# A change to a kernel

A Trainium2 kernel in raw Bass. Each change is traced through the code before it is run; then its result is given, and at the end why.

## The inputs

From the reference program:

~~~python
D_MODEL = 1024
BATCH = 1
SEQ = 512
DEPTH = 1
DEC_BATCH = 8
DEC_SEQ = 1
PAST_LEN = 4096
PAGE_SIZE = 128
HEAD_DIM = 64
W_MIX = D_MODEL
W_ATT = W_MIX // 2
W_MLSTM = W_MIX - W_ATT
H_ATT = W_ATT // HEAD_DIM
H_MLSTM = W_MLSTM // HEAD_DIM
DILATIONS = ((128, 1), (512, 4), (2048, 16))
MAX_WINDOW = 2048
ATT_BLOCK = 128
ROPE_THETA = 10000.0
CONV_W = 4
MLSTM_CHUNK = 64
PEER_HEADS = 8
PEER_NKEYS = 128
PEER_EXPERTS = PEER_NKEYS * PEER_NKEYS
PEER_DKEY = 256
PEER_TOPK = 16
PEER_BLOCK = 256
PROJ_SIZES = (W_ATT, W_ATT, W_ATT, 2 * W_MLSTM, W_MLSTM, 2 * H_MLSTM, W_MLSTM)
PROJ = sum(PROJ_SIZES)
EPS = 1e-6
NEG = -1e30
kernel_name = 'hymba_dilated_mlstm_peer_step'
_drawn_inputs = setup_inputs
def setup_inputs(seed: int = 0) -> dict:
    key = jax.random.key(seed)
    ks = jax.random.split(key, 24)
    f32 = jnp.float32
    def nrm(k, shape, scale):
        return scale * jax.random.normal(k, shape, f32)
    wb = min(MAX_WINDOW, PAST_LEN)
    forget_bias = jnp.linspace(3.0, 6.0, H_MLSTM, dtype=f32)
    b_gates = jnp.concatenate([nrm(ks[8], (DEPTH, H_MLSTM), 0.1),
                               forget_bias[None, :] + nrm(ks[9], (DEPTH, H_MLSTM), 0.1)], axis=-1)
    return {
        'x_prompt': nrm(ks[0], (BATCH, SEQ, D_MODEL), 1.0),
        'x_sample': nrm(ks[1], (DEC_BATCH, DEC_SEQ, D_MODEL), 1.0),
        'cache_attn_k': nrm(ks[2], (DEPTH, DEC_BATCH, wb, H_ATT, HEAD_DIM), 1.0),
        'cache_attn_v': nrm(ks[3], (DEPTH, DEC_BATCH, wb, H_ATT, HEAD_DIM), 1.0),
        'state_mlstm_C': nrm(ks[4], (DEPTH, DEC_BATCH, H_MLSTM, HEAD_DIM, HEAD_DIM), 0.1),
        'state_mlstm_n': nrm(ks[5], (DEPTH, DEC_BATCH, H_MLSTM, HEAD_DIM), 0.1),
        'state_mlstm_m': nrm(ks[6], (DEPTH, DEC_BATCH, H_MLSTM), 0.5),
        'state_mlstm_conv': nrm(ks[7], (DEPTH, DEC_BATCH, CONV_W - 1, 2 * W_MLSTM), 1.0),
        'norm1_g': 1.0 + nrm(ks[10], (DEPTH, D_MODEL), 0.02),
        'w_in': nrm(ks[11], (DEPTH, D_MODEL, PROJ), D_MODEL ** -0.5),
        'att_qnorm_g': 1.0 + nrm(ks[12], (DEPTH, HEAD_DIM), 0.02),
        'att_knorm_g': 1.0 + nrm(ks[13], (DEPTH, HEAD_DIM), 0.02),
        'b_gates': b_gates,
        'mlstm_conv_w': nrm(ks[14], (DEPTH, CONV_W, 2 * W_MLSTM), CONV_W ** -0.5),
        'mlstm_conv_b': nrm(ks[15], (DEPTH, 2 * W_MLSTM), 0.02),
        'mlstm_norm_g': 1.0 + nrm(ks[16], (DEPTH, W_MLSTM), 0.02),
        'w_out': nrm(ks[17], (DEPTH, W_MIX, D_MODEL), W_MIX ** -0.5),
        'norm2_g': 1.0 + nrm(ks[18], (DEPTH, D_MODEL), 0.02),
        'peer_w_query': nrm(ks[19], (DEPTH, D_MODEL, PEER_HEADS * PEER_DKEY), D_MODEL ** -0.5),
        'peer_qnorm_g': 1.0 + nrm(ks[20], (DEPTH, PEER_DKEY), 0.02),
        'peer_subkeys': nrm(ks[21], (DEPTH, PEER_HEADS, 2, PEER_NKEYS, PEER_DKEY // 2), (PEER_DKEY // 2) ** -0.5),
        'peer_u': nrm(ks[22], (DEPTH, PEER_EXPERTS, D_MODEL), D_MODEL ** -0.5),
        'peer_v': nrm(ks[23], (DEPTH, PEER_EXPERTS, D_MODEL), PEER_HEADS ** -0.5),
    }
def setup_inputs(seed=0):
    import zlib
    import numpy as np
    out = dict(_drawn_inputs(seed))
    spreads = {}
    factors = {'att_qnorm_g': 7.507,
     'att_knorm_g': 2.824,
     'mlstm_norm_g': 2.905,
     'norm2_g': 3.147,
     'peer_qnorm_g': 3.573}
    for name, (base, spread) in spreads.items():
        noise = np.random.default_rng([zlib.crc32(name.encode()), seed]).standard_normal(out[name].shape)
        drawn = base * np.exp(spread * noise) if base else spread * noise
        out[name] = jnp.asarray(drawn.astype(out[name].dtype))
    for name, factor in factors.items():
        out[name] = (out[name] * factor).astype(out[name].dtype)
    return out
~~~

## The kernel

This version passes the check below. Parts that the changes do not touch are left out, as marked.

~~~python
import math
import concourse.bass as bass
from concourse import mybir
F32 = mybir.dt.float32
BF16 = mybir.dt.bfloat16
U32 = mybir.dt.uint32
ALU = mybir.AluOpType
ACT = mybir.ActivationFunctionType
AX = mybir.AxisListType
P = 128
D = 1024
KT = D // P
SEQ = 512
DB = 8
NT = SEQ + DB
HALF = NT // 2
NPT = SEQ // P
NTT = NPT + 1
H = 8
DH = 64
WID = H * DH
CW = 4
TOPK = 16
NKEYS = 128
EPS = 1e-6
NEG = -1e30
LOWEST = -3.0e38
# ... lines 28 to 32 left out
GATED = SEQ - P
EXTRA = 8
DENSE = GATED - EXTRA
NBLK = GATED // TB
QUADS = TB // 4
# ... lines 38 to 41 left out
NSC = 16
TROWS = 10
# ... lines 44 to 49 left out
KEPT = EXTRA + P + DB
# ... lines 51 to 59 left out
COLT = 32
# ... lines 61 to 79 left out
    return P if i < NPT else DB
def queries_before(h):
# ... lines 82 to 96 stand in the diff
    u += [("mo", 0), ("sS",), ("mo", 1), ("sP",), ("mo", 2), ("mo", 3), ("S", *att[0]), ("S", *att[1])]
    for n in range(0, len(att), 2):
# ... lines 99 to 109 stand in the diff
        for g, a in queries_before(h):
            u += [("wq", 2 * g + a, f) for f in range(2)]
# ... lines 112 to 118 left out
def trunk_and_peer(nc, I, O):
# ... lines 120 to 129 left out
    def claim(eng, key):
        n = place[key]
        if n >= RING:
            eng.wait_ge(free[n % RING], n // RING)
        return bank[n % RING]
    def made(ins, key):
        ins.then_inc(full[place[key] % RING], 1)
    def arrived(eng, key):
        n = place[key]
        eng.wait_ge(full[n % RING], n // RING + 1)
        return bank[n % RING]
    def release(ins, key):
        ins.then_inc(free[place[key] % RING], 1)
    def emptied(eng, key):
        n = place[key]
        eng.wait_ge(free[n % RING], n // RING + 1)
    base = (nc.sbuf_base + 63) // 64 * 64
    def put(name, shape, dt, off):
        return nc.alloc_sbuf_tensor_at(name, shape, dt, offset=off)
    HT = KT * NT * 4
    a0 = base
    xT = put("xT", [P, KT, NT], F32, a0)
    hs0 = a0 + HT
    h_hi = put("h_hi", [P, KT, NT], BF16, hs0)
# ... lines 154 to 159 stand in the diff
    s_lists = put("s_lists", [DB * H, 3, TOPK], F32, c0 + 4352)
    s_vrow, s_arow, s_gate = s_lists[:, 0, :].bitcast(U32), s_lists[:, 1, :].bitcast(U32), s_lists[:, 2, :]
    s_tmp = put("s_tmp", [DB * H, 2, TOPK], F32, c0 + 4672)
# ... lines 163 to 166 left out
    t_dots, t_wts = [put(n, [P, TSLOTS], F32, c0 + 4928 + 4 * TSLOTS * (3 + k)) for k, n in enumerate(["t_dots", "t_wts"])]
    t_who = put("t_who", [P, 1], F32, c0 + 4928 + 20 * TSLOTS)
    xsel = put("xsel", [P, EXTRA], F32, c0 + 8064)
# ... lines 170 to 175 stand in the diff
    Pd = put("Pd", [DB, H], F32, c0 + 7712)
    k0 = c0 + 4 * NT * 4
    const = put("const", [P, C_END], F32, k0)
    par = put("par", [P, P_END], F32, k0 + C_END * 4)
    s_acc = put("s_acc", [P, D], F32, k0 + (C_END + P_END) * 4)
    ones = put("ones", [P, P], F32, k0 + (C_END + P_END + 1024) * 4)
# ... lines 182 to 187 stand in the diff
    column = const[:, C_COL:C_END].rearrange("p (b c) -> p b c", c=DB)
    maskt = const[:, C_MASK:C_MASK + SEQ]
# ... lines 190 to 199 left out
    nM = [put(f"nM{h}", [P, SEQ], F32, B0 + 8320 + 2048 * h if h < 4 else hs0 + 2048 * (h - 4)) for h in range(H)]
    C0 = B0 + HT
    sqT = put("sqT", [P, KT, NT], F32, C0)
    mqkT = put("mqkT", [P, KT, NT], F32, C0)
    hraw = put("hraw", [P, NTT, WID], F32, C0)
    ht = put("ht", [P, WID], F32, C0 + 12288)
# ... lines 206 to 211 left out
    qkT = put("qkT", [P, KT, NT], F32, D0)
    mixM = put("mixM", [P, 4, NT], F32, D0 + HT // 2)
    E0 = D0 + HT
# ... lines 215 to 219 left out
    ktok = put("ktok", [P, NPT, WID], F32, E0 + 10240)
    dm = [put(f"dm{b}", [P, NPT, P], F32, at) for b, at in enumerate((C0 + 10240, E0 + 18432))]
    F0 = E0 + 20480
    zv = put("zv", [P, NTT, WID], F32, F0)
    Cst = put("Cst", [DH + 1, H, DH], F32, F0 + 4096)
    sgo = put("sgo", [P, NTT, WID], F32, F0 + 10240)
    skT = put("skT", [P, 2 * H, P], F32, F0 + 10240)
    mv1 = put("mv1", [P, NTT, H, DH + 1], F32, F0 + 20480)
    G0 = F0 + 20480 + 10400
    Sb = [put(f"Sb{b}", [P, SEQ], F32, G0 + 2048 * b) for b in range(3)]
    Pb = [put(f"Pb{b}", [P, SEQ], F32, G0 + 6144 + 2048 * b) for b in range(3)]
    PTb = [put(f"PTb{b}", [P, NPT, P], F32, G0 + 12288 + 2048 * b) for b in range(3)]
    negmask = put("negmask", [P, SEQ], F32, G0 + 18432)
    rt = put("rt", [P, WID], F32, G0 + 12288)
# ... lines 234 to 243 stand in the diff
    sml = put("sml", [P, 512], F32, G0 + 16384)
    rstd2 = put("rstd2", [P, NT], F32, G0)
    W0 = G0 + 20480
# ... lines 247 to 250 left out
    X0 = W0 + 32768
    wg = put("wg", [P, KT, 16], F32, X0)
# ... lines 253 to 259 stand in the diff
    CI = [put(f"CI{b}", [P, TOPK], U32, E0 + 768 + 64 * b) for b in range(2)]
    abu = put("abu", [P, 2, TOPK], U32, E0 + 896)
# ... lines 262 to 317 left out
    ybank = [pa[:, m, :] for m in range(KT)]
    d_qk = nc.dram_tensor("d_qk", (2, DB, WID), F32).ap()
# ... lines 320 to 325 stand in the diff
    d_gate = nc.dram_tensor("d_gate", (NBLK, P, NKEYS, TB), F32).ap()
    d_act = nc.dram_tensor("d_act", (NG, P, GC, GATED), F32).ap()
    d_w = nc.dram_tensor("d_w", (NG, P, 2 * GC * GATED), BF16).ap()
    d_acts = nc.dram_tensor("d_acts", (NKEYS * P * KEPT, 1), F32).ap()
# ... lines 330 to 336 left out
    dve, act_o, pool_o = sems("dve_order act_order pool_order")
    ones_set, sq_done, h_done, head_squares, ax_done, ln_done, lf_done, m_done, enm_done = sems(
        "ones_set sq_done h_done head_squares ax_done ln_done lf_done m_done enm_done")
    conv_done, silu_done, kscaled, conv_out = sems("conv_done silu_done kscaled conv_out")
    rope_done, new_done, kp_out, vp_out, m_out = sems("rope_done new_done kp_out vp_out m_out")
    att_exp, att_inv, att_pv, att_out = sems(
        "att_exp att_inverse att_pv att_out")
    ml_diag, ml_exp, ml_wk, ml_norm = sems("ml_diag ml_exp ml_wk ml_norm")
    q_in = [sem(f"query_row_in{b}") for b in range(3)]
    n_in = [sem(f"row_maxima_in{half}") for half in range(2)]
    wa_made, wa_added = sems("attention_out_made attention_out_added")
    scr_g, scr_qk, scr_v = sems("scr_g scr_qk scr_v")
    sml_in, ss_in, h4_in, c_in = sems("sml_in ss_in h4_in c_in")
# ... lines 350 to 372 left out
    GAINS = NPT
# ... lines 374 to 379 left out
        def __call__(self, ins, signal=None):
# ... lines 381 to 384 left out
        def release(self, ins, key):
            release(ins, key)
            emptied(self.eng, key)
    ATT = [(i, h) for i in range(NPT) for h in range(H)]
    UNITS = [(h, i, P) for h in range(H) for i in range(NPT)] + [(H, NPT, DB * H)]
    TILE = [(P, H * TOPK)] * NPT + [(DB * H, TOPK)]
# ... lines 391 to 404 left out
    with nc.allow_non_contiguous_dma(reason="a few hundred small elements of the decode batch"), block as blk:
        @blk.sync
        def _(sp):
# ... lines 408 to 431 left out
            def load_query(b):
                sp.dma_start(qrow[b % 3][:, :], d_q[b].partition_broadcast(P)).then_inc(q_in[b % 3], 16)
# ... lines 434 to 437 left out
            sp.wait_ge(conv_done, 8)
            sp.wait_ge(conv_out, CONV_OUT)
# ... lines 440 to 446 stand in the diff
                load_cache(m)
                if m == 5:
                    load_weights(6)
            sp.wait_ge(ms_made, 1)
            sp.dma_start(d_h, sml[:, 170:202]).then_inc(par_in, 16)
# ... lines 452 to 458 left out
            sp.wait_ge(n_in[0], 64)
            for n in range(7, len(WGROUPS)):
                load_weights(n)
                if n == 9:
                    sp.dma_start(skT[:, :, :], I["sk"]).then_inc(const_in, 16)
# ... lines 464 to 467 left out
            def store_activations(g):
                sp.wait_ge(a_gelu, GC * (g + 1))
                if g < EARLY:
                    sp.dma_start(d_act[g], act_f[g % 2][:, :, 0:GATED]).then_inc(a_stored[g % 2], 16)
                kept = d_acts[GC * P * KEPT * g:GC * P * KEPT * (g + 1), :].rearrange("(c p b) o -> p c (b o)", p=P, b=KEPT)
                sp.dma_start(kept, act_f[g % 2][:, :, DENSE:NT]).then_inc(as_stored[g % 2], 16)
# ... lines 474 to 556 left out
        def _(pool):
# ... lines 558 to 563 left out
            pool.dma_start(O["convs"][:, :, 2, :], mqkT[:, :, SEQ:NT]).then_inc(conv_out, 16)
            pool.dma_start(O["convp"], mqkT[:, :, SEQ - 3:SEQ]).then_inc(conv_out, 16)
            pool.wait_ge(lf_done, 1)
            pool.dma_start(d_g[0].rearrange("b h -> h b"), ig[:, SEQ:NT]).then_inc(scr_g, 16)
            pool.dma_start(d_g[1].rearrange("b h -> h b"), lf[:, SEQ:NT]).then_inc(scr_g, 16)
            pool.wait_ge(m_done, 1)
            pool.dma_start(O["mp"], mrow[:, SEQ - 1:SEQ]).then_inc(m_out, 16)
            pool.wait_ge(h_done, KT)
            pool.dma_start(Cs[:, :, :], I["C0"]).then_inc(c_in, 16)
# ... lines 573 to 585 stand in the diff
            pool.dma_start(d_new, st[0:DB, 184:192]).then_inc(scr_v, 16)
            pool.wait_ge(scr_g, 32)
# ... lines 588 to 609 left out
            pool.dma_start(O["ks"], zk[0:DB, NPT, :]).then_inc(kp_out, 16)
# ... lines 611 to 617 left out
            for i in range(GAINS):
                emptied(pool, ("mo", i))
                pool.tensor_tensor(sgo[:, i, :], sgo[:, i, :], par[:, P_GM:P_GM + WID], ALU.mult).then_inc(pool_o, 1)
            def load_maxima(h):
                pool.dma_start(nM[h][:, :], d_n[h].partition_broadcast(P)).then_inc(n_in[h // 4], 16)
            def diagonal(h):
                pool.wait_ge(n_in[h // 4], 64)
                if h >= 2:
# ... lines 626 to 651 stand in the diff
                pool.wait_ge(sq2_done, m + 1)
                if m > 1:
                    pool.wait_ge(pool_o, GAINS + m - 1)
                pool.tensor_tensor(sq2sum[:, :], sq2sum[:, :] if m > 1 else sq2T[:, 0, :], sq2T[:, m, :], ALU.add
                                   ).then_inc(pool_o, 1)
# ... lines 657 to 662 left out
            for u, (h, i, r) in enumerate(UNITS):
                P4 = lambda x: x.then_inc(pool_o, 1)
                pool.wait_ge(one_hot, u + 1)
                P4(pool.tensor_copy(ixf[0:r, :, :], ixs[u % 4][0:r, :, :]))
                pool.wait_ge(pool_o, SQUARES + 5 * u + 1)
                P4(pool.tensor_tensor(picked[0:r], eq[u % 2][0:r], ixf[0:r, :, :].unsqueeze(3).to_broadcast(
                    [r, 2, TOPK, TOPK]), ALU.mult))
                for n, (src, dst) in enumerate(((picked, fold8), (fold8, fold4), (fold4, fold2))):
                    w = 8 >> n
                    pool.wait_ge(pool_o, SQUARES + 5 * u + 2 + n)
                    P4(pool.tensor_tensor(dst[0:r], src[0:r, :, 0:w, :], src[0:r, :, w:2 * w, :], ALU.add))
                pool.wait_ge(pool_o, SQUARES + 5 * u + 5)
# ... lines 675 to 680 left out
            for half in range(HALVES):
                for h in range(H):
                    at = EXTRA * (H * half + h)
# ... lines 684 to 712 left out
        def _(act):
            A = act.activation
            def copy(key, dst, src):
                release(A(dst, src, ACT.Copy), key)
            act.wait_ge(par_in, 16)
            for k in range(KT):
                act.wait_ge(x_in[k // 2], 16)
                A(hT[:, k, :], xT[:, k, :], ACT.Copy, scale=par[:, P_G1 + k:P_G1 + k + 1]).then_inc(h_done, 1)
            act.wait_ge(ax_done, 1)
            A(lfm[:, :], ax[:, :], ACT.Exp, scale=-1.0).then_inc(act_o, 1)
            act.wait_ge(act_o, 1)
            A(lfm[:, :], lfm[:, :], ACT.Ln, bias=1.0).then_inc(ln_done, 1)
# ... lines 725 to 733 left out
            for c in range(8):
                act.wait_ge(conv_done, c + 1)
# ... lines 736 to 741 stand in the diff
                release(A(zv[:, i, :], bk[:, :], ACT.Copy, scale=token_rms[:, i:i + 1]), ("v", i))
            def mlstm_v(i):
                bk = arrived(act, ("mv", i))
                release(A(mv1[:, i, :, 0:DH], bk[:, :].rearrange("p (h d) -> p h d", h=H), ACT.Copy,
                          scale=token_rms[:, i:i + 1]), ("mv", i))
# ... lines 747 to 752 left out
            release(A(mv1[0:DB, NPT, :, 0:DH], bk[COLT:COLT + DB, :].rearrange("p (h d) -> p h d", h=H), ACT.Copy,
                      scale=token_rms[0:DB, NPT:NTT]), ("vm8",))
            act.wait_ge(conv_out, CONV_OUT)
# ... lines 756 to 765 stand in the diff
                release(A(kT[:, :, i * P:(i + 1) * P], bk[:, :].rearrange("p (c t) -> p c t", c=4), ACT.Copy), ("kT", i))
            for i in range(NPT):
# ... lines 768 to 770 left out
            A(sml[:, 166:169], sml[:, 163:166], ACT.Exp).then_inc(ms_exp, 1)
            output_gate(0)
            act.wait_ge(s_neg, 1)
            A(SS[:, :], SS[:, :], ACT.Exp, bias=st[0:64, 141:142], accum_out=st[0:64, 142:143]).then_inc(s_exp, 1)
            for i in range(1, NPT):
                output_gate(i)
            def attended(i):
                act.wait_ge(att_pv, H // 2 * (i + 1))
                if i == 0:
# ... lines 780 to 805 stand in the diff
                A(Pb[n % 3][:, 0:(i + 1) * P], Sb[n % 3][:, 0:(i + 1) * P], ACT.Exp, scale=-1.0,
                  bias=st[:, 312 + n % 3:313 + n % 3],
                  accum_out=st[:, 20 + n % 16:21 + n % 16]).then_inc(att_exp, 1)
                if h == 3 and i >= 1:
                    attended(i - 1)
                if n - 2 in TURNED:
                    key = TURNED[n - 2]
                    bk = arrived(act, key)
                    if key[0] == "kt":
# ... lines 815 to 849 stand in the diff
                copy(("mM", i), mixM[:, :, i * P:i * P + r],
                     bk[:, 0:4 * r].rearrange("p (c t) -> p c t", c=4))
# ... lines 852 to 889 left out
            def evacuate(q):
# ... lines 891 to 894 left out
                at = 4 * (q % QUADS)
# ... lines 896 to 956 left out
        def _(v):
            do = Ordered(v, dve)
            tt, ts, stt = v.tensor_tensor, v.tensor_scalar, v.scalar_tensor_tensor
# ... lines 960 to 989 left out
            for n, dst in enumerate((ig, fx)):
                for f in range(2):
                    at = COLT * (2 * n + f)
                    t = slice(f * HALF, (f + 1) * HALF)
                    ins = tt(dst[:, t], bk[at:at + H, 0:HALF], rstd[at:at + H, t], ALU.mult)
# ... lines 995 to 1001 left out
            def decay_scans():
                v.wait_ge(ln_done, 1)
                do(tt(lf[:, :], fx[:, :], lfm[:, :], ALU.subtract), lf_done)
                do(v.tensor_tensor_scan(cumB[:, 0:SEQ], ones_row[:, :], lf[:, 0:SEQ], 0.0, ALU.mult, ALU.add))
                do(tt(arow[:, :], ig[:, 0:SEQ], cumB[:, 0:SEQ], ALU.subtract))
# ... lines 1007 to 1012 stand in the diff
                      par[:, P_CW:P_CW + 32].rearrange("p (c w) -> p c w", w=4)[:, :, j:j + 1].to_broadcast([P, KT, DB]),
# ... lines 1014 to 1138 left out
            def inverse_sum(n):
                v.wait_ge(att_exp, n + 1)
                v.reciprocal(st[:, 36 + n % 4:37 + n % 4], st[:, 20 + n % 16:21 + n % 16]).then_inc(att_inv, 1)
            def inverse_diagonal(n):
# ... lines 1143 to 1145 left out
                tt(inv_sum[n % 4][:, :], ident, st[:, 36 + n % 4:37 + n % 4].to_broadcast([P, P]), ALU.mult).then_inc(att_inv, 1)
# ... lines 1147 to 1150 left out
            for n, (i, h) in enumerate(ATT):
# ... lines 1152 to 1163 left out
                if n == 3 * DB + 1:
                    v.wait_ge(v_used, DB)
                    for g in range(3):
# ... lines 1167 to 1222 stand in the diff
            do(ts(nv, nv, 1.0 / DH, EPS, ALU.mult, ALU.add))
            add_attention_out(KT - 2, [1])
            inv_sqrt(ny, nv, na)
            for i in range(NTT):
                r = rows(i)
                h3 = hraw[0:r, i, :].rearrange("p (h d) -> p h d", h=H)
                ins = tt(h3, h3, ny[0:r, i * H:(i + 1) * H].unsqueeze(2).to_broadcast([r, H, DH]), ALU.mult)
                if i < NPT:
                    ins.then_inc(ml_norm, 1)
                else:
                    do(ins)
                    tt(hraw[0:r, i, :], hraw[0:r, i, :], sgo[0:r, i, :], ALU.mult).then_inc(ml_norm, 1)
# ... lines 1235 to 1265 left out
            at = {}
# ... lines 1267 to 1579 left out
        def _(pe):
            def product(dst, pairs, key=None, each=None):
                for n, (l, r) in enumerate(pairs):
                    if each:
                        pe.wait_ge(each, n + 1)
                    mm = pe.matmul(dst, l, r, start=(n == 0), stop=(n == len(pairs) - 1))
                if key:
                    made(mm, key)
                return mm
            def turn(dst, src, n):
                return pe.transpose(dst, src, ident[0:n, 0:n])
# ... lines 1591 to 1601 left out
            for k in range(KT):
                pe.wait_ge(h_done, k + 1)
                for n in range(2):
                    for f in range(2):
                        at = COLT * (2 * n + f)
# ... lines 1607 to 1641 left out
            pe.wait_ge(kscaled, 4)
            for n, key in enumerate((("sq",), ("sk",))):
                bk = claim(pe, key)
# ... lines 1645 to 1650 stand in the diff
                    pe.wait_ge(rope_done, 2 * NTT)
                for g, z in (("qT", zq), ("kT", zk)):
# ... lines 1653 to 1668 left out
            def decode_values(b):
                pe.wait_ge(v_weighted, b + 1)
                w = weights_arrived(pe, "mo")
                pe.matmul(dacc[3 * COLT:3 * COLT + DB, :], hT[:, b, SEQ:NT], w[:, b, :], start=(b == 0), stop=(b == DB - 1),
                          skip_group_check=True)
# ... lines 1674 to 1682 left out
            def scores(n):
                for i, h in ATT[n:n + 2]:
                    bk = claim(pe, ("S", i, h))
                    ps = slice(64 * (h % 2), 64 * (h % 2) + 64)
                    product(bk[:, 0:(i + 1) * P], [(qT[ps, i, h // 2, :], kT[ps, h // 2, 0:(i + 1) * P])],
                            ("S", i, h))
            def values(n):
# ... lines 1690 to 1692 left out
                if h == 0 and i >= 2:
                    pe.wait_ge(att_out, i - 1)
# ... lines 1695 to 1699 left out
            def turned(key):
                bk = claim(pe, key)
# ... lines 1702 to 1712 stand in the diff
                        mm = turn(bk[:, c * DB:(c + 1) * DB], dtok[:, c * P:(c + 1) * P], DB)
                made(mm, key)
# ... lines 1715 to 1723 left out
            for n, (i, h) in enumerate(ATT):
# ... lines 1725 to 1733 left out
                if n % 2 == 0 and n >= 2:
                    values(n - 2)
# ... lines 1736 to 1752 stand in the diff
                    if m >= 1:
# ... lines 1754 to 1792 stand in the diff
                pe.wait_ge(ml_norm, i + 1)
                for c in range(4):
# ... lines 1795 to 1931 left out
    for at, fn in ((C_COS, np.cos), (C_SIN, np.sin)):
# ... lines 1933 to 1941 left out
def kernel(x_prompt, x_sample, cache_attn_k, cache_attn_v, state_mlstm_C, state_mlstm_n, state_mlstm_m,
# ... lines 1943 to 1948 left out
    A = np.ascontiguousarray
# ... lines 1950 to 1954 left out
    at = dict(q=0, k=WID, v=2 * WID, mqk0=3 * WID, mqk1=4 * WID, mv=5 * WID, mo=6 * WID + 16)
# ... lines 1956 to 1977 left out
    ins = dict(
        const=const, par=par, sel=sel,
        xT=A(by_part(x_all.T)),
        wg=A(by_part(w[:, 6 * WID:6 * WID + 16])),
        w=A(np.stack([by_part(g) for g in groups])),
        cst=A(np.asarray(state_mlstm_conv)[0].reshape(DB, 3, KT, P).transpose(3, 2, 1, 0)),
        ck=A(np.asarray(cache_attn_k)[0].reshape(DB, NCACHE, WID)),
        cv=A(np.asarray(cache_attn_v)[0].reshape(DB, NCACHE, WID)),
        C0=A(np.asarray(state_mlstm_C)[0].reshape(P, 32, DH)),
        sk=A(np.asarray(peer_subkeys)[0].reshape(2 * H, NKEYS, P).transpose(2, 0, 1)),
# ... lines 1988 to 2012 left out
~~~

## The check

Each version is built for the chip and then run in the instruction-level simulator with its race detector on. The run must end, and the outputs must be finite and agree with the reference within bounds. A version can fail by a data race, a semaphore race, a deadlock, NaN or inf, wrong values, a read of memory that it has not written, or a refusal by the build. The simulator fills memory that was never written with NaN and refuses most reads of bytes that still belong to an earlier tile.

## Change 1, to the kernel above

~~~diff
--- before.py
+++ after.py
@@ -82,15 +82,15 @@
     if h == 0:
         return [(0, 0), (0, 1)]
     return ([(1, 0)] if h == 1 else []) + [(h, 1)] + ([(h + 1, 0)] if h + 1 < H else [])
-DECAYED = {28: (0, [0]), 29: (0, [1]), 30: (1, [0]), 31: (1, [1])}
+DECAYED = {28: 0, 30: 1}
 DECODED = {1: 2, 4: 3, 13: 4, 16: 5, 19: 6, 22: 7}
-TURNED = {8: ("kt", 0), 12: ("kt", 1), 16: ("kt", 2), 20: ("kt", 3), 24: ("aT",), 26: ("mA",)}
+TURNED = {8: ("kt", 0), 12: ("kt", 1), 16: ("kt", 2), 20: ("kt", 3), 26: ("mA",)}
 def psum_plan():
     u = [("n1", f) for f in range(2)]
     u += [("gg",)]
     u += [("mqk", c, f) for c in range(8) for f in range(2)] + [("rt",)]
     u += [("q", i) for i in range(NPT)] + [("qk8",)] + [(g, i) for g in ("k", "v") for i in range(NPT)]
-    u += [("vm8",), ("sq",), ("sk",)]
+    u += [("vm8",), ("sq",), ("sk",), ("aT",)]
     for i in range(NPT):
         u += [("mv", i), ("qT", i), ("kT", i)]
     att = [(i, h) for i in range(NPT) for h in range(H)]
@@ -99,11 +99,12 @@
         u += [("S", *at) for at in att[n + 2:n + 4]] + [("PT", *at) for at in att[n:n + 2]]
         if n in TURNED:
             u += [TURNED[n]]
-    pair = lambda h: [("ST", h + x, k) for k in range(3) for x in range(2)]
-    u += pair(0)
-    for h in range(0, H, 2):
-        u += [("NC", h), ("NC", h + 1)]
-        u += pair(h + 2) if h + 2 < H else []
+    diagonal = lambda pair: [("ST", 2 * pair + x) for x in range(2)]
+    u += [("CC", 0), ("CC", 1)] + diagonal(0) + [("CC", 2), ("CC", 3)]
+    for pair in range(H // 2):
+        u += diagonal(pair + 1) if pair + 1 < H // 2 else []
+        u += [("NC", 2 * pair + x) for x in range(2)]
+    u += [("CT",)]
     u += [("mM", i) for i in range(NTT)]
     u += [("wo", m, f) for m in range(8) for f in range(2)]
     for h in range(H):
@@ -154,6 +155,8 @@
     h_lo = put("h_lo", [P, KT, NT], BF16, hs0 + HT // 2)
     ig, fx, lf, ax, lfm, cumB, nrow, mrow = [put(n, [H, NT], F32, hs0 + 2080 * k) for k, n in enumerate(
         ["ig", "fx", "lf", "ax", "lfm", "cumB", "nrow", "mrow"])]
+    since, until = [put(n, [H, w], F32, hs0 + 2080 * 3 + at) for n, w, at in (("since", GATED, 0), ("until", SEQ, 4 * GATED))]
+    rates = put("rates", [H, GATED + SEQ], F32, hs0 + 2080 * 3)
     c0 = hs0 + HT
     tables = put("tables", [P, 4, GATED], BF16, c0)
     s_int = put("s_int", [DB * H, 3, TOPK], U32, c0 + 4160)
@@ -170,6 +173,7 @@
     ones_row = put("ones_row", [H, SEQ], F32, c0)
     arow = put("arow", [H, SEQ], F32, c0 + 2048)
     enm = put("enm", [H, SEQ], F32, c0 + 4096)
+    carried = put("carried", [P, H // 2, GATED], F32, c0)
     sSc = put("sSc", [P, 3, DB, H], F32, c0 + 6144)
     PTs = put("PTs", [P, 192], F32, c0 + 6912)
     dP = put("dP", [64, H], F32, c0 + 7680)
@@ -182,6 +186,7 @@
     st = put("stats", [P, 384], F32, k0 + (C_END + P_END + 1024 + 128) * 4)
     e0 = k0 + (C_END + P_END + 1024 + 128 + 384) * 4
     token_eps, token_rms, token_eps1 = st[:, 328:333], st[:, 333:338], st[:, 338:343]
+    final = st[:, 343:375]
     nv, na, ny = st[:, 192:232], st[:, 232:272], st[:, 272:312]
     ident = const[:, C_IDENT:C_IDENT + P]
     iota = const[:, C_IOTA:C_IOTA + P]
@@ -234,10 +239,10 @@
     rt2 = put("rt2", [P, WID], F32, G0 + 14336)
     rstd = put("rstd", [P, NT], F32, G0 + 16384)
     msq, mtmp = [put(n, [P, NT], F32, G0 + 8192 + 2080 * k) for k, n in enumerate(["msq", "mtmp"])]
-    OJ = [0, 512, 896, 1152]
-    Dm = [put(f"Dm{b}", [P, 1280], F32, (C0 if b < 2 else G0) + 5120 * (b % 2)) for b in range(4)]
-    decays = lambda h: Dm[h if h < 2 else 2 + h % 2]
-    sdm = [put(f"sdm{b}", [P, 1280], F32, G0 + 10240 + 5120 * b) for b in range(2)]
+    Dd = [put(f"Dd{h}", [P, NPT, P], F32, (C0 if h < 4 else G0) + 2048 * (h % 4)) for h in range(H)]
+    sdm = [put(f"sdm{b}", [P, NPT, P], F32, G0 + 8192 + 2048 * b) for b in range(4)]
+    qs = [put(f"qs{b}", [P, GATED], F32, G0 + 16384 + 1536 * b) for b in range(2)]
+    Cc = put("Cc", [P, NPT, H // 2, DH + 1], F32, E0)
     Cs = put("Cs", [P, 32, DH], F32, G0)
     Ct = put("Ct", [P, 32, DH], F32, G0 + 8192)
     kprod = put("kprod", [P, 3, WID], F32, G0 + 8192)
@@ -253,7 +258,6 @@
     cst = put("cst", [P, KT, 3, DB], F32, X0 + 512)
     convt = put("convt", [P, KT, 3, DB], F32, X0 + 1280)
     inv_sum = [put(f"inv_sum{b}", [P, P], F32, X0 + 512 * b) for b in range(4)]
-    wk = [put(f"wk{b}", [P, NPT, DH], F32, X0 + 1024 * b) for b in range(2)]
     assert X0 + 2048 <= nc.sbuf_usable_end, (X0 + 2048 - nc.sbuf_usable_end)
     vals = [put(f"vals{b}", [P, 2, TOPK], F32, E0 + 128 * b) for b in range(2)]
     ixs = [put(f"ixs{b}", [P, 2, TOPK], U32, E0 + 256 + 128 * b) for b in range(4)]
@@ -320,6 +324,7 @@
     d_v = nc.dram_tensor("d_v", (DB, WID), F32).ap()
     d_q = nc.dram_tensor("d_q", (DB, WID), F32).ap()
     d_n = nc.dram_tensor("d_n", (H, SEQ), F32).ap()
+    d_since = nc.dram_tensor("d_since", (H, GATED), F32).ap()
     d_g = nc.dram_tensor("d_g", (2, DB, H), F32).ap()
     d_new = nc.dram_tensor("d_new", (DB, H), F32).ap()
     d_h = nc.dram_tensor("d_h", (P, 32), F32).ap()
@@ -440,7 +445,7 @@
             for m in range(3):
                 load_cache(m)
             load_weights(5)
-            sp.wait_ge(scr_g, 64)
+            sp.wait_ge(scr_g, 80)
             for m in range(3):
                 load_query(m)
             for m in range(3, DB + 4):
@@ -573,13 +578,20 @@
             pool.wait_ge(m_done, 2)
             pool.wait_ge(scr_g, 32)
             pool.dma_start(d_n, nrow[:, 0:SEQ]).then_inc(scr_g, 16)
-            pool.wait_ge(scr_g, 48)
+            pool.wait_ge(enm_done, 2)
+            pool.dma_start(d_since, since[:, :]).then_inc(scr_g, 16)
+            pool.wait_ge(scr_g, 64)
             pool.wait_ge(rope_done, NTT)
             pool.dma_start(d_q, zq[0:DB, NPT, :]).then_inc(scr_g, 16)
             emptied(pool, ("sq",))
             emptied(pool, ("sk",))
             for t in range(2):
                 pool.dma_start(d_qk[t], qks[t][:, :]).then_inc(scr_qk, 16)
+            pool.wait_ge(c_in, 16)
+            emptied(pool, ("aT",))
+            for x in range(2):
+                pool.dma_start(carried[DH * x:DH * (x + 1), :, :], d_since.rearrange("(p x) t -> x p t", x=2)[x]
+                               .partition_broadcast(DH)).then_inc(c_in, 16)
             emptied(pool, ("vm8",))
             pool.dma_start(d_v.rearrange("b (h d) -> b h d", h=H), mv1[0:DB, NPT, :, 0:DH]).then_inc(scr_v, 16)
             pool.wait_ge(new_done, 1)
@@ -626,26 +638,27 @@
                     pool.wait_ge(ml_exp, h - 1)
                 pool.tensor_tensor(dm[h % 2][:, :, :], nM[h][:, :].rearrange("p (j t) -> p j t", j=NPT),
                                    causal.unsqueeze(1).to_broadcast([P, NPT, P]), ALU.add).then_inc(ml_diag, 1)
+            def weigh_keys(j):
+                emptied(pool, ("kt", j))
+                keys = ktok[:, j, :].rearrange("p (h d) -> p h d", h=H)
+                pool.tensor_tensor(keys, keys, final[:, j * H:(j + 1) * H].unsqueeze(2).to_broadcast([P, H, DH]), ALU.mult
+                                   ).then_inc(ml_wk, 1)
             pool.wait_ge(par_in, 32)
             pool.wait_ge(v_used, DB)
             for h in range(4):
                 load_maxima(h)
+            pool.dma_start(hraw[0:DB, NPT, :], d_h.rearrange("(b x) v -> b x v", b=DB)).then_inc(h4_in, 16)
             pool.wait_ge(kp_out, KP_OUT)
             diagonal(0)
             diagonal(1)
+            for j in range(NPT):
+                weigh_keys(j)
             emptied(pool, ("S", *ATT[-1]))
             for h in range(4, H):
                 load_maxima(h)
-            diagonal(2)
-            diagonal(3)
-            pool.wait_ge(ml_wk, 2 * NPT)
-            for k in range(3):
-                emptied(pool, ("ST", 1, k))
-            pool.dma_start(hraw[0:DB, NPT, :], d_h.rearrange("(b x) v -> b x v", b=DB)).then_inc(h4_in, 16)
-            for h in range(4, H):
+            for h in range(2, H):
                 diagonal(h)
-            for h in range(H):
-                emptied(pool, ("NC", h))
+            emptied(pool, ("CT",))
             pool.dma_start(O["Cp"].rearrange("h v k -> v h k"), Cst[0:DH, :, :]).then_inc(Cp_out, 16)
             pool.dma_start(O["np"], Cst[DH:DH + 1, :, :]).then_inc(Cp_out, 16)
             for m in range(1, KT):
@@ -736,6 +749,8 @@
                 A(qkT[:, c, :], qkT[:, c, :], ACT.Silu).then_inc(silu_done, 1)
             act.wait_ge(m_done, 1)
             A(enm[:, :], mrow[:, 0:SEQ], ACT.Exp, scale=-1.0).then_inc(enm_done, 1)
+            act.wait_ge(m_done, 3)
+            A(rates[:, :], rates[:, :], ACT.Exp).then_inc(enm_done, 1)
             emptied(act, ("rt",))
             for i in range(NPT):
                 bk = arrived(act, ("v", i))
@@ -756,10 +771,13 @@
             for n, key in enumerate((("sq",), ("sk",))):
                 bk = arrived(act, key)
                 copy(key, qks[n][:, :], bk[0:DB, :])
+            bk = arrived(act, ("aT",))
+            A(st[:, 48:112], bk[:, 0:64], ACT.Copy)
+            copy(("aT",), final, bk[:, 64:96])
             def turned_tile(i):
                 if i == 0:
                     act.wait_ge(m_done, 1)
-                    act.wait_ge(scr_g, 32)
+                    act.wait_ge(scr_g, 64)
                 bk = arrived(act, ("qT", i))
                 release(A(qT[:, i, :, :], bk[:, :].rearrange("p (c t) -> p c t", c=4), ACT.Copy, scale=-1.0), ("qT", i))
                 bk = arrived(act, ("kT", i))
@@ -780,26 +798,15 @@
                     act.wait_ge(v_used, NPT)
                 A(mixA[:, :, i * P:(i + 1) * P], acc[i % 2][:, :].rearrange("p (c t) -> p c t", c=4), ACT.Copy
                   ).then_inc(att_out, 1)
-            def decay(h, parts=range(2)):
-                act.wait_ge(n_in[h // 4], 64)
+            def decay(h):
                 emptied(act, ("aT",))
-                if h >= 4:
-                    act.wait_ge(ml_wk, NPT * (h - 1))
-                    for k in range(3):
-                        emptied(act, ("ST", h - 2, k))
-                if 0 in parts:
-                    for j in range(NPT - 1):
-                        A(decays(h)[:, OJ[j] + P:OJ[j] + (NPT - j) * P], nM[h][:, (j + 1) * P:SEQ], ACT.Exp,
-                          bias=st[:, 48 + j * H + h:49 + j * H + h])
-                if 1 in parts:
-                    act.wait_ge(ml_diag, h + 1)
-                    for j in range(NPT):
-                        ins = A(decays(h)[:, OJ[j]:OJ[j] + P], dm[h % 2][:, j, :], ACT.Exp,
-                                bias=st[:, 48 + j * H + h:49 + j * H + h])
-                    ins.then_inc(ml_exp, 1)
+                act.wait_ge(ml_diag, h + 1)
+                for j in range(NPT):
+                    ins = A(Dd[h][:, j, :], dm[h % 2][:, j, :], ACT.Exp, bias=st[:, 48 + j * H + h:49 + j * H + h])
+                ins.then_inc(ml_exp, 1)
             for n, (i, h) in enumerate(ATT):
                 if n in DECAYED:
-                    decay(*DECAYED[n])
+                    decay(DECAYED[n])
                 emptied(act, ("S", i, h))
                 if n >= 3:
                     arrived(act, ("PT", *ATT[n - 3]))
@@ -815,35 +822,20 @@
                         if key[1] == 0:
                             act.wait_ge(kp_out, KP_OUT)
                         copy(key, ktok[:, key[1], :], bk[:, :])
-                    elif key[0] == "aT":
-                        copy(key, st[:, 48:112], bk[:, 0:64])
                     else:
                         copy(key, mixA[:, :, SEQ:NT], bk[:, 0:4 * DB].rearrange("p (c t) -> p c t", c=4))
+            decay(2)
             attended(NPT - 1)
             act.wait_ge(vp_out, VP_OUT)
-            emptied(act, ("aT",))
             act.wait_ge(att_out, NPT)
-            def keys_decayed(h):
-                b = h % 2
-                act.wait_ge(ml_exp, h + 1)
-                if h >= 2:
-                    arrived(act, ("NC", h - 2))
-                for j in range(NPT):
-                    last = OJ[j] + (NPT - j) * P - 1
-                    now = decays(h)[:, last:last + 1]
-                    if h == 0:
-                        emptied(act, ("kt", j))
-                    A(wk[b][:, j, :], ktok[:, j, h * DH:(h + 1) * DH], ACT.Copy, scale=now).then_inc(ml_wk, 1)
-            keys_decayed(0)
-            for h in range(H):
-                if h + 1 < H:
-                    keys_decayed(h + 1)
-                if h + 2 < H:
-                    decay(h + 2)
-                if h == 3:
+            for h in range(3, H):
+                decay(h)
+                if h == 4:
                     act.wait_ge(v_used, DB)
                     A(sgo[0:DB, NPT, :], dacc[3 * COLT:3 * COLT + DB, :], ACT.Sigmoid, scale=token_rms[0:DB, NPT:NTT]
                       ).then_inc(act_o, 1)
+            bk = arrived(act, ("CT",))
+            copy(("CT",), Cst[:, :, :].rearrange("p h k -> p (h k)"), bk[0:DH + 1, :])
             for i in range(NTT):
                 r = rows(i)
                 bk = arrived(act, ("mM", i))
@@ -1007,6 +999,12 @@
                 do(v.tensor_tensor_scan(nrow[:, 0:SEQ], ones_row[:, :], arow[:, :], 0.0, ALU.mult, ALU.max))
                 do(tt(mrow[:, 0:SEQ], cumB[:, 0:SEQ], nrow[:, 0:SEQ], ALU.add), m_done)
                 do(ts(nrow[:, 0:SEQ], nrow[:, 0:SEQ], -1.0, None, ALU.mult), m_done)
+                blocks = lambda x: x.rearrange("p (j t) -> p j t", t=P)
+                ends = nrow[:, P - 1:SEQ:P]
+                do(tt(blocks(since[:, :]), blocks(nrow[:, P:SEQ]), ends[:, 0:NPT - 1].unsqueeze(2).to_broadcast(
+                    [H, NPT - 1, P]), ALU.subtract))
+                do(tt(blocks(until[:, :]), blocks(arow[:, :]), ends.unsqueeze(2).to_broadcast([H, NPT, P]), ALU.add),
+                   m_done)
             v.wait_ge(cst_in, 16)
             for j in range(CW - 1):
                 do(tt(convt[:, :, j, :], cst[:, :, j, :],
@@ -1167,56 +1165,72 @@
                         do(tt(dtok[:, :], dtok[:, :], dacc[COLT * g:COLT * g + DB, :], ALU.add),
                            new_done if g == 2 else None)
             v.wait_ge(conv_out, CONV_OUT)
-            def scores_decayed(h):
-                for x in range(2):
-                    v.wait_ge(ml_exp, h + x + 1)
-                    if h >= 2:
-                        arrived(v, ("NC", h + x - 2))
-                for k, js in enumerate(((0,), (1, 3), (2,))):
-                    for x in range(2):
-                        bk = arrived(v, ("ST", h + x, k))
-                        for j in js:
-                            w, at = (NPT - j) * P, 3 * P if j == 3 else 0
-                            ins = tt(sdm[x][:, OJ[j]:OJ[j] + w], bk[:, at:at + w], decays(h + x)[:, OJ[j]:OJ[j] + w], ALU.mult)
-                            if j == js[-1]:
-                                release(ins, ("ST", h + x, k))
+            def states(j):
+                bk = arrived(v, ("CC", j))
+                new = bk[:, 0:(H // 2) * (DH + 1)].rearrange("p (c d) -> p c d", c=H // 2)
+                if j == 0:
+                    do.release(v.tensor_copy(Cc[:, 0, :, :], new), ("CC", 0))
+                else:
+                    kept = carried[:, :, j * P - 1:j * P].to_broadcast([P, H // 2, DH + 1])
+                    do(tt(Cc[:, j, :, :], Cc[:, j - 1, :, :], kept, ALU.mult))
+                    do.release(tt(Cc[:, j, :, :], Cc[:, j, :, :], new, ALU.add), ("CC", j))
+            def scores_decayed(pair):
+                for h in (2 * pair, 2 * pair + 1):
+                    v.wait_ge(ml_exp, h + 1)
+                    if h >= 4:
+                        arrived(v, ("NC", h - 4))
+                    bk = arrived(v, ("ST", h))
+                    release(tt(sdm[h % 4][:, :, :], bk.rearrange("p (j t) -> p j t", j=NPT), Dd[h][:, :, :], ALU.mult),
+                            ("ST", h))
+                do(tt(qs[pair % 2][:, :], qkT[:, pair, P:SEQ], carried[:, pair, :], ALU.mult), kscaled)
             def add_attention_out(m, fs=range(2)):
                 for f in fs:
                     t = slice(f * HALF, (f + 1) * HALF)
                     v.wait_ge(wa_made, 2 * m + f + 1)
                     do(tt(xT[:, m, t], xT[:, m, t], acc[f][:, 0:HALF], ALU.add), wa_added)
+            def heads_out(pair):
+                hs = range(2 * pair, 2 * pair + 2)
+                den = st[:, 112:120].rearrange("p (x i) -> p x i", x=2)
+                sums = [arrived(v, ("NC", h))[:, 0:NPT * (DH + 1)].rearrange("p (i d) -> p i d", i=NPT) for h in hs]
+                for x in range(2):
+                    do(v.tensor_copy(den[:, x, :], sums[x][:, :, DH]))
+                do(stt(den, den, -1.0, den, ALU.mult, ALU.max))
+                do(tt(den, den, st[:, 80:112].rearrange("p (i h) -> p h i", h=H)[:, 2 * pair:2 * pair + 2, :], ALU.max))
+                do(v.reciprocal(den, den))
+                for x, h in enumerate(hs):
+                    do.release(tt(hraw[:, 0:NPT, h * DH:(h + 1) * DH], sums[x][:, :, 0:DH],
+                                  den[:, x, :].unsqueeze(2).to_broadcast([P, NPT, DH]), ALU.mult), ("NC", h))
+            def heads_gated(pair):
+                cols = slice(2 * pair * DH, 2 * (pair + 1) * DH)
+                hh = hraw[:, 0:NPT, cols]
+                square = ht[:, :].rearrange("p (i d) -> p i d", i=NPT)
+                do(tt(square, hh, hh, ALU.mult))
+                do(v.tensor_reduce(nv[:, 0:NPT * H].rearrange("p (i h) -> p i h", h=H)[:, :, 2 * pair:2 * pair + 2],
+                                   square.rearrange("p i (x d) -> p i x d", x=2), AX.X, ALU.add))
+                if pair == 0:
+                    v.wait_ge(pool_o, GAINS)
+                do(tt(hh, hh, sgo[:, 0:NPT, cols], ALU.mult))
+            v.wait_ge(c_in, 48)
+            states(0)
+            states(1)
             scores_decayed(0)
-            def head_out(h):
-                bk = arrived(v, ("NC", h))
-                do(v.tensor_copy(Cst[:, h, :], bk[0:DH + 1, 4 * (DH + 1):4 * (DH + 1) + DH]))
-                num = bk[:, 0:4 * (DH + 1)].rearrange("p (i d) -> p i d", i=NPT)
-                den = st[:, 112:116]
-                do(v.tensor_copy(den, num[:, :, DH]))
-                do(stt(den, den, -1.0, den, ALU.mult, ALU.max))
-                do(tt(den, den, st[:, 80 + h:112:H], ALU.max))
-                do(v.reciprocal(den, den))
-                if h == 0:
-                    v.wait_ge(ml_wk, 2 * NPT)
-                hh = hraw[:, 0:NPT, h * DH:(h + 1) * DH]
-                do.release(tt(hh, num[:, :, 0:DH], den.unsqueeze(2).to_broadcast([P, NPT, DH]), ALU.mult), ("NC", h))
-                do(tt(ht[:, 0:NPT * DH].rearrange("p (i d) -> p i d", i=NPT), hh, hh, ALU.mult))
-                do(v.tensor_reduce(nv[:, h:NPT * H:H], ht[:, 0:NPT * DH].rearrange("p (i d) -> p i d", i=NPT),
-                                   AX.X, ALU.add))
-                if h == 0:
-                    v.wait_ge(pool_o, GAINS)
-                do(tt(hh, hh, sgo[:, 0:NPT, h * DH:(h + 1) * DH], ALU.mult))
-            for h in range(0, H, 2):
-                if h >= 2:
-                    scores_decayed(h)
-                    add_attention_out(h - 1)
-                if h + 2 < H:
-                    add_attention_out(h)
-                head_out(h)
-                head_out(h + 1)
-                if h == 2:
+            states(2)
+            states(3)
+            PAIRS = H // 2
+            for pair in range(PAIRS):
+                if pair + 1 < PAIRS:
+                    scores_decayed(pair + 1)
+                    add_attention_out(2 * pair)
+                else:
+                    add_attention_out(2 * pair - 1)
+                heads_out(pair)
+                if pair + 2 < PAIRS:
+                    add_attention_out(2 * pair + 1)
+                heads_gated(pair)
+                if pair == 0:
                     v.wait_ge(h4_in, 16)
                     head_stat(hraw[0:DB, NPT, :], ht, NPT)
-                if h == 4:
+                if pair == 2:
                     v.wait_ge(act_o, 2)
                     do(tt(sgo[0:DB, NPT, :], sgo[0:DB, NPT, :], par[0:DB, P_GM:P_GM + WID], ALU.mult))
             add_attention_out(KT - 2, [0])
@@ -1645,6 +1659,12 @@
                 for c in range(4):
                     mm = turn(bk[0:DB, c * P:(c + 1) * P], qkT[:, 4 * n + c, SEQ:NT], P)
                 made(mm, key)
+            bk = claim(pe, ("aT",))
+            pe.wait_ge(enm_done, 2)
+            for x, src in enumerate((arow, enm, until)):
+                for i in range(NPT):
+                    mm = turn(bk[:, x * 32 + i * H:x * 32 + (i + 1) * H], src[:, i * P:(i + 1) * P], H)
+            made(mm, ("aT",))
             for i in range(NPT):
                 token_tile("mv", i)
                 if i == 0:
@@ -1702,11 +1722,6 @@
                 if key[0] == "kt":
                     for c in range(4):
                         mm = turn(bk[:, c * P:(c + 1) * P], qkT[:, 4 + c, key[1] * P:(key[1] + 1) * P], P)
-                elif key[0] == "aT":
-                    pe.wait_ge(enm_done, 1)
-                    for x, src in enumerate((arow, enm)):
-                        for i in range(NPT):
-                            mm = turn(bk[:, x * 32 + i * H:x * 32 + (i + 1) * H], src[:, i * P:(i + 1) * P], H)
                 else:
                     pe.wait_ge(new_done, 2)
                     for c in range(4):
@@ -1736,17 +1751,24 @@
                 if n - 1 in TURNED:
                     turned(TURNED[n - 1])
             values(len(ATT) - 2)
-            def decay_scores(h, ks):
-                for k, js in ((k, js) for k, js in enumerate(((0,), (1, 3), (2,))) if k in ks):
-                    bks = [claim(pe, ("ST", h + x, k)) for x in range(2)]
-                    for j in js:
-                        w, at = (NPT - j) * P, 3 * P if j == 3 else 0
-                        for x in range(2):
-                            ps = slice(64 * x, 64 * x + 64)
-                            mm = product(bks[x][:, at:at + w],
-                                         [(qkT[ps, 4 + h // 2, j * P:(j + 1) * P], qkT[ps, h // 2, j * P:SEQ])])
-                            if j == js[-1]:
-                                made(mm, ("ST", h + x, k))
+            def chunk_states(j):
+                bk = claim(pe, ("CC", j))
+                emptied(pe, ("mv", j))
+                pe.wait_ge(ml_wk, j + 1)
+                for h in range(H):
+                    mm = pe.matmul(bk[DH * (h % 2):DH * (h % 2 + 1), h // 2 * (DH + 1):(h // 2 + 1) * (DH + 1)],
+                                   ktok[:, j, h * DH:(h + 1) * DH], mv1[:, j, h, :], start=True, stop=True,
+                                   skip_group_check=True)
+                made(mm, ("CC", j))
+            def diagonal_scores(pair):
+                bks = [claim(pe, ("ST", 2 * pair + x)) for x in range(2)]
+                for j in range(NPT):
+                    t = slice(j * P, (j + 1) * P)
+                    for x in range(2):
+                        ps = slice(DH * x, DH * (x + 1))
+                        mm = product(bks[x][:, t], [(qkT[ps, 4 + pair, t], qkT[ps, pair, t])])
+                        if j == NPT - 1:
+                            made(mm, ("ST", 2 * pair + x))
             def attention_out(m, fs=range(2)):
                 w = weights_arrived(pe, f"wo{m // 4}")
                 for f in fs:
@@ -1754,39 +1776,49 @@
                         pe.wait_ge(wa_added, 2 * (m - 1) + f + 1)
                     product(acc[f][:, 0:HALF], [(w[:, k, (m % 4) * P:(m % 4 + 1) * P], mixA[:, k, halves[f]])
                                                 for k in range(4)]).then_inc(wa_made, 1)
-            decay_scores(0, [0, 1])
-            def numerators(h):
-                b = h % 2
-                bk = claim(pe, ("NC", h))
-                for k in range(3):
-                    emptied(pe, ("ST", h, k))
-                if h == 0:
-                    for i in range(NPT):
-                        emptied(pe, ("mv", i))
+            def numerators(pair):
+                hs = range(2 * pair, 2 * pair + 2)
+                bks = [claim(pe, ("NC", h)) for h in hs]
+                for h in hs:
+                    emptied(pe, ("ST", h))
+                pe.wait_ge(kscaled, 4 + pair + 1)
+                for j in range(NPT - 1):
+                    emptied(pe, ("CC", j))
                 for i in range(NPT):
-                    product(bk[:, i * (DH + 1):(i + 1) * (DH + 1)],
-                            [(sdm[b][:, OJ[j] + (i - j) * P:OJ[j] + (i - j + 1) * P], mv1[:, j, h, :])
-                             for j in range(i + 1)])
-                pe.wait_ge(ml_wk, NPT * (h + 1))
-                product(bk[0:DH + 1, 4 * (DH + 1):4 * (DH + 1) + DH], [(mv1[:, j, h, :], wk[b][:, j, :]) for j in range(NPT)],
-                        ("NC", h))
+                    out = slice(i * (DH + 1), (i + 1) * (DH + 1))
+                    for x, h in enumerate(hs):
+                        mm = pe.matmul(bks[x][:, out], sdm[h % 4][:, i, :], mv1[:, i, h, :], start=True, stop=(i == 0))
+                    for x, h in enumerate(hs):
+                        ps = slice(DH * x, DH * (x + 1))
+                        if i > 0:
+                            mm = pe.matmul(bks[x][:, out], qs[pair % 2][ps, (i - 1) * P:i * P], Cc[ps, i - 1, pair, :],
+                                           start=False, stop=True)
+                        if i == NPT - 1:
+                            made(mm, ("NC", h))
+            chunk_states(0)
+            chunk_states(1)
+            diagonal_scores(0)
+            chunk_states(2)
+            chunk_states(3)
             emptied(pe, ("mA",))
-            pe.wait_ge(att_out, NPT)
-            attention_out(0, [0])
-            decay_scores(0, [2])
-            attention_out(0, [1])
-            for h in range(0, H, 2):
-                if 2 <= h < H - 2:
-                    attention_out(h)
-                numerators(h)
-                numerators(h + 1)
-                if h + 2 < H:
-                    decay_scores(h + 2, [0, 1])
-                    attention_out(h + 1, [0])
-                    decay_scores(h + 2, [2])
-                    attention_out(h + 1, [1])
+            for pair in range(H // 2):
+                if pair + 1 < H // 2:
+                    diagonal_scores(pair + 1)
+                    if pair == 0:
+                        pe.wait_ge(att_out, NPT)
+                    attention_out(2 * pair)
+                else:
+                    attention_out(2 * pair - 1)
+                numerators(pair)
+                if pair + 2 < H // 2:
+                    attention_out(2 * pair + 1)
             attention_out(KT - 2)
             attention_out(KT - 1)
+            emptied(pe, ("CC", NPT - 1))
+            bk = claim(pe, ("CT",))
+            for c in range(H // 2):
+                mm = turn(bk[0:DH + 1, c * P:(c + 1) * P], Cc[:, NPT - 1, c, :], P)
+            made(mm, ("CT",))
             for i in range(NTT):
                 r = rows(i)
                 bk = claim(pe, ("mM", i))
~~~

### Trace

1. The diff, in order.
 - PSUM plan: `("aT",)` moves to just after `("sk",)`. `CC`, one `ST` per head, `NC` by pairs and `CT` replace the three-bank `ST` scheme.
 - SBUF: `since`, `until`, `rates` at `hs0 + 6240`; `carried` at `c0`; `final = st[:, 343:375]`; `Dd`, four `sdm`, two `qs`, `Cc`; `wk` goes.
 - DRAM: `d_since`.
 - SP: `scr_g` 64 becomes 80.
 - Pool: stores `since`, loads `carried` (`c_in` 48), adds `weigh_keys`, issues the `h4_in` DMA earlier.
 - ACT: exponentials of `rates`, early `aT` copy, diagonal-only `decay`, `CT` copy.
 - DVE: `since`/`until`, `states`, new `scores_decayed`, `heads_out`, `heads_gated`.
 - PE: `chunk_states`, `diagonal_scores`, new `numerators`, `CT` transposes.

2. Do `since` and `until` overwrite live bytes? `since` is 384·4 = 1536 bytes and `until` 2048, so they cover 3584 of the 4160 bytes of `ax` and `lfm`. `lf = fx - lfm` runs on DVE before the scans, and the ACT read of `ax` precedes `ln_done`. `rates` spans exactly both. ACT waits `m_done` 3, which `until` raises last.

3. Signs and indices. `nrow` is negated before `ends` is used, so `since` = M at the previous block's end − M_t, and `until` = a_t − M at its own block's end. M is a running maximum, so neither exceeds 0 and Exp cannot overflow. Trip j=1 of `states` takes `carried[:, :, 127:128]`, which is t=255: exp(M_127 − M_255), the right factor. Trip j=3 takes column 383, t=511.

4. `scr_g`: two DMAs make 32, `d_n` 48, `d_since` 64. Pool waits 64 before issuing `d_q`, so a value of 64 means every earlier DMA landed in full; SP's 80 then includes `d_q`. ACT's wait of 64 before `qT` covers the new DMA read of `since`. This respects the Trainium skill's DMA page, which warns that DMAs sharing a semaphore can fill each other's count.

5. `c_in`: could `carried`'s increments satisfy a wait meant for `Cs`? `pool.wait_ge(c_in, 16)` stands before both loads, and DVE waits 48, the full total. The broadcasts read `d_since` after `scr_g` 64. Row x+2p goes to partitions 64x..64x+63, pair p, matching the `qkT` head layout.

6. `carried` is 4·384·4 = 6144 bytes at `c0`: it covers `ones_row`, `arow` and `enm` and ends where `sSc` starts. `emptied(pool, ("aT",))` puts the load after the transposes of `arow` and `enm`, and the scans that read `ones_row` precede those. `tables`, also at `c0`, belongs to a later stage.

7. Can the earlier `aT` deadlock? PE waits `enm_done` 2 after `sk`. ACT raises it before its `v` copies, needing only DVE's scans beyond what it already needed. ACT copies `sq`, `sk`, `aT` in plan order, then the turned tiles. Twelve transposes fill columns 0..95; `final` gets 64..95 as i·8+h, the index `weigh_keys` uses. No cycle appears.

8. `weigh_keys(j)` waits `emptied(("kt", j))`, so `ktok` is written, and `final` was ordered by the earlier `aT` wait. Both operands are SBUF, legal for GpSimd. PE waits `ml_wk` j+1; increments run 1..4.

9. Overlaps of the decay tiles. `Dd[0..3]` occupy C0..C0+8192, the same bytes as `hraw` tiles 0..3. Does `heads_out(0)` destroy `Dd[2]`, `Dd[3]`? At pair 0 `scores_decayed(1)` runs first on DVE, and its final `do` follows both reads. `hraw[0:DB, NPT, :]` begins at C0+8192, clear of `Dd` and ending below `dm[0]` at C0+10240. Its DMA now waits only `par_in` 32 and `v_used` DB. The old `Dm[1]` also covered those bytes, but only from ACT trips 30 and 31. Buffers placed there by lines 206 to 211 are not visible, so a little doubt stays.

10. G0. `Dd[4..7]` take 0..8192 (`Sb`, `Pb[0]`), written after `att_out` NPT. `sdm` takes 8192..16384 and `qs` 16384..19456, over `Pb`, `PTb`, `sml` and `negmask`. DVE first waits for `CC` 0, which PE issues after `values(len(ATT) - 2)`; the PSUM page states matmuls complete in program order, so the `PTb` reads are finished. The `d_h` DMA read of `sml` is covered: Pool waits `par_in` 32 before raising `ml_wk`.

11. `chunk_states`: eight matmuls per bank, 64×65 each, columns to 260, partitions 0 or 64. Each `start=True` clears bits and not data, by the PSUM page, and each group is one matmul, so no sum is lost. Both partition halves are written before DVE reads `new`.

12. `numerators`: i=0 is one matmul. At i=1 the `start=True` in bank x is followed in that bank only by its own `start=False` to the same columns; the other head has another bank. So the bits are set and the state term adds. i=3 uses `qs` columns 256..383 and `Cc[ps, 2]`. PE waits `kscaled` 4+pair+1, and DVE raises it once per pair. Reuse: h=4 and 5 wait `NC` 0 and 1 before `sdm[0]`, `sdm[1]` and `qs[0]` are rewritten.

13. Claims: PE order is CC0, CC1, ST0, ST1, CC2, CC3, ST2, ST3, NC0, NC1, ST4, ST5, NC2, NC3, and so on to CT, exactly the plan. DVE releases run CC0, CC1, ST0, ST1, CC2, CC3, ST2, ST3, NC0, NC1. Every key has one release. The `acc` handshake goes m = 0,1,2,3,4,5,6,7 on both sides, each `add_attention_out` preceded by its PE product. For m=1, PE needs `wa_added` from m=0, which DVE gives before it waits on `NC` 0.

14. `decay(2)` stands before `attended(3)`. It needs `diagonal(2)`, which needs `emptied` of the last `S`; DVE supplies that without `attended(3)`. `dm[0]` reuse waits `ml_exp` 1. For `diagonal(7)` the wait is 6, met by `decay(5)`. It closes.

15. `CT`: `Cc[:, 3, c, :]` of 128×65 transposes to 65×128, columns c·128+64x+k, which is head 2c+x in `Cst`. `Cst` lies over `zv`, and ACT has waited `vp_out` and `att_out`. Pool's output DMA waits `emptied(("CT",))`. `Cc` at E0 is 4160 bytes, below `ktok` at E0+10240.

16. Outputs: `den` is 2×4 in `st[:, 112:120]`, and `enm` is at 80+8i+h, sliced right. `heads_gated` squares before gating, as the removed code did. `do` orders these dependent DVE operations; the body of `Ordered` (381 to 384) and other uses of `st` columns 116..119 and 343..374 are left out.

17. Weighing: the riskiest new accesses are `hraw` over `Dd[2..3]`, closed by `scores_decayed(pair + 1)` preceding `heads_out(pair)`, and the earlier `h4_in` DMA, whose visible overlaps are clear. No printed line yields a failure. The forecast is a pass, with the doubt lying in unseen buffers at C0+8192 and in `st`.

Verdict before the run: it passes the check (chance of passing: 77 in 100).

### Result

The version read memory that it had not written, or went out of bounds.

~~~text
RuntimeError: Attempt to read data for sbuf tensor rates_62 (id: 19) accessed memory that's potentially conflicting with
  - since_60 (line 149, 
~~~

## Trying a fix

The message refuses a read through `rates_62` because its bytes conflict with `since_60`; it is cut after "line 149,". The change allocates `since`, `until` and `rates` as three tensors from `hs0 + 2080 * 3`: 1536, 2048 and 3584 bytes. DVE writes through `since` and `until`, raising `m_done` to 3; ACT then evaluates `A(rates[:, :], rates[:, :], ACT.Exp)`. The order is sound, but the bytes belong to the two written tensors, never to `rates`. Writing back through `rates` would likewise leave the `d_since` store and the `until` transposes reading through foreign names. A repair can give every writer and reader one tensor. Slices of `rates` do so at the allocation, keeping the single exponential. `final` is already a slice of `st`; no second such alias appears among the new tensors.

~~~diff
--- before.py
+++ after.py
@@ -156,6 +156,6 @@
     ig, fx, lf, ax, lfm, cumB, nrow, mrow = [put(n, [H, NT], F32, hs0 + 2080 * k) for k, n in enumerate(
         ["ig", "fx", "lf", "ax", "lfm", "cumB", "nrow", "mrow"])]
-    since, until = [put(n, [H, w], F32, hs0 + 2080 * 3 + at) for n, w, at in (("since", GATED, 0), ("until", SEQ, 4 * GATED))]
     rates = put("rates", [H, GATED + SEQ], F32, hs0 + 2080 * 3)
+    since, until = rates[:, 0:GATED], rates[:, GATED:GATED + SEQ]
     c0 = hs0 + HT
     tables = put("tables", [P, 4, GATED], BF16, c0)
~~~

The DVE writes, the exponential, the store to `d_since` and the transposes now all address `rates`, at the same bytes as before. Columns 0..383 and 384..895 are both written, so the exponential reads no gap. Slicing a slice follows the pattern of `nv`, and no space total or semaphore count moves. The risk left is a later fault that the early stop hid, in the reused bytes at `E0`, `G0` or `st`. Chance of passing: 77 in 100.

The patched version failed with a data race.

~~~text
RaceCondition: Single-core race (core 0)
READ(rates_60) without proper synchronization with prior op WRITE(qrow0_88) that updates query_row_in0 to 16, but this READ only waited on query_row_in0 >= 0. The prior op is SDMA packets on HWDGE queue of SP (qSPDynamicHW) engines 0,1,2,3,4,5,6,7,8,9,10,11,12,13,14,15 (#22 on engine 0).
Prior Instruction I-317 :  SP DMACopy wait:S[scr_g]>=80 out=[dt.float32@qrow0_88_set:[[512, 128], [1, 512]]] in=[dt.float32@d_q_set:[[0, 128], [1, 512]]] queue=qSPDynamicHW mode=Copy oob_is_err=True cce_op=AluOpType.bypass single_packet=False ant_dge_precooked=True  update:S[query_row_in0]+=16
[cut]
~~~

### A second try, on top of the first

The first fault is gone; one that it hid shows: a read of `rates` racing with the SP load of `qrow0`, which waits only `scr_g` 80. The message is cut before the reading instruction. By elimination it is likely PE's `until` transposes: the exponential precedes `enm_done` 2, hence the `d_since` store, and `scr_g` 80 counts that store. PE also starts on `enm_done` 2, but nothing in `scr_g` reports its reads finished. The left-out `qrow` addresses evidently reuse these bytes. Moving `aT` onto `until` while SP counts only stores set this off. SP needs PE's completion signal before its first query; `arrived` for `aT` supplies it without awaiting ACT's copy. Pool's `carried` loads already wait for `aT`, and ACT copies `aT` before its turned tiles.

~~~diff
--- before.py
+++ after.py
@@ -447,4 +447,5 @@
             load_weights(5)
             sp.wait_ge(scr_g, 80)
+            arrived(sp, ("aT",))
             for m in range(3):
                 load_query(m)
~~~

The signal sits on the last `aT` transpose, after every `until` read, so all three first query loads follow those reads. A later increment of that `full` semaphore comes from PE after the counted one. The new risk is a deadlock: PE must reach `aT` without queries, caches from 3 on or `load_weights(6)`. Group 6 is likely `mo`, used later, but the weight order and part of DVE's order are left out. Another hidden fault also stays possible. Chance of passing: 76 in 100.

The patched version passed the check.

The run confirms both patches together: slices of `rates` give its bytes one owner, and `arrived(sp, ("aT",))` orders PE's reads before the query loads. The first patch changes no byte and no order and only answers the check; the second adds an order that the program lacked. The patched version was not run on a chip. SP's later loads now wait for `aT` too. The `qrow` addresses stand in left-out lines, but the race message itself shows that `qrow0` overlaps `rates`. That message is cut before its reader; of the three readers of `rates` in the diff, `scr_g` 80 leaves out only PE's, and the pass with that one wait added bears this out.

## Why change 1 failed

The rule that decides the first fault is stated in the check: most reads of bytes that still belong to an earlier tile are refused. `rates` had no writer of its own before its Exp. The failing addresses held the intended values, and `until` raised the third `m_done`; by the code this first objection is the checker's only, and no run on a chip shows it.

The second fault is one of order. A DMA may overwrite bytes only after all their readers have finished, and a count that reports some readers may say nothing of another. `scr_g` 80 covers ACT's exponential and the `d_since` store, but not PE's reads of `until`.

Before the change `aT` read only `arow` and `enm`, which start at `c0 + 2048` and `c0 + 4096`. By the printed lines `ax` and `lfm` had no reader left once `lf` was made, and SP's wait for `scr_g` 64 came after that. Giving those bytes a PE reader removed that protection.

The trace in hindsight. Step 2 went wrong. It asked only what `since` and `until` overwrite, and treated bytes written through them as readable through `rates`. The printed definition, the Exp and the check's ownership rule were enough to show the refusal before the run. Its byte sums hold. It did not ask what next overwrites those bytes; the `qrow` addresses are left out, so that overlap could not be read from the page.

Step 4 passed over the same aliasing: it called ACT's wait sound for "the new DMA read of `since`", and step 7 counted the transposes of `until`. Both would read, under the old names, bytes last written as `rates`. Step 4 also took SP's 80 as complete because it includes `d_q`; it did not ask whether that count orders PE's reads of `until`, which the printed waits show it does not.

The sentence "No printed line yields a failure" in step 17 is false: the printed Exp on `rates` yields one.

To carry over. When a change places several separately allocated tensors on the same bytes, check that every read goes through the tensor that last wrote them; one tile with slices is accepted here where most reads under an overlapping name that did not write the bytes are refused, even with exact bytes and order. When reused bytes gain a new reader, check also that the next writer of those bytes is ordered after that reader.
